# A change to a kernel

A Trainium2 kernel in Tile. Each change is traced through the code before it is run; then its result is given, and at the end why.

## The inputs

From the reference program:

~~~python
D_MODEL = 2048
BATCH = 1
SEQ = 256
DEPTH = 1
GRID_W = 64
WIN_H = 8
WIN_W = 16
Q_BLOCK = 128
HEAD_DIM = 128
NA_WIDTH = D_MODEL // 2
NA_HEADS = NA_WIDTH // HEAD_DIM
SSM_WIDTH = D_MODEL // 4
SSM_CH = 16
SSM_GROUPS = SSM_WIDTH // SSM_CH
SSM_STATE = 64
MEM_WIDTH = D_MODEL // 4
MEM_HEADS = 4
MEM_HEAD_DIM = MEM_WIDTH // MEM_HEADS
N_MEM = 256
MIX_WIDTH = NA_WIDTH + SSM_WIDTH + MEM_WIDTH
IN_WIDTH = 3 * NA_WIDTH + SSM_WIDTH + MEM_WIDTH
D_FF = 4 * D_MODEL
EPS = 1e-6
DT_MIN = 1e-3
DT_MAX = 1e-1
LAM_RE_MAX = -1e-4
kernel_name = "hybrid_natten_s5_memory_block"
_first_inputs = setup_inputs
_narrow_inputs = setup_inputs
~~~

The reference program's inputs, by name, type and shape:

~~~text
x: float32 [1, 256, 2048]
mem: float32 [1, 256, 2048]
norm_mix_pre: float32 [1, 2048]
w_in: float32 [1, 2048, 4096]
na_rpb: float32 [1, 8, 15, 31]
ssm_lam_re: float32 [1, 2, 32, 64]
ssm_lam_im: float32 [1, 2, 32, 64]
ssm_log_dt: float32 [1, 2, 32]
ssm_b_re: float32 [1, 2, 32, 64, 16]
ssm_b_im: float32 [1, 2, 32, 64, 16]
ssm_c_re: float32 [1, 2, 32, 16, 64]
ssm_c_im: float32 [1, 2, 32, 16, 64]
ssm_d: float32 [1, 32, 16]
w_glu: float32 [1, 512, 512]
b_glu: float32 [1, 512]
mem_norm: float32 [1, 2048]
w_mem_kv: float32 [1, 2048, 1024]
out_norm_na: float32 [1, 1024]
out_norm_ssm: float32 [1, 512]
out_norm_mem: float32 [1, 512]
w_out: float32 [1, 2048, 2048]
norm_mix_post: float32 [1, 2048]
norm_mlp_pre: float32 [1, 2048]
w_ff1: float32 [1, 2048, 8192]
w_ff2: float32 [1, 8192, 2048]
norm_mlp_post: float32 [1, 2048]
~~~

## The kernel

This version passes the check below. Parts that the changes do not touch are left out, as marked.

~~~python
import math
from contextlib import ExitStack
import numpy as np
import concourse.bass as bass
import concourse.tile as tile
from concourse import mybir
from concourse._compat import with_exitstack
from concourse.masks import make_identity
F32 = mybir.dt.float32
F32R = mybir.dt.float32r
I32 = mybir.dt.int32
AF = mybir.ActivationFunctionType
# ... lines 13 to 16 left out
D = 2048
KT = D // 128
# ... lines 19 to 23 left out
MEMH = 4
EPS = 1e-6
LAM_RE_MAX = -1e-4
SCALE = 128 ** -0.5
MASKED = -3.0e38
# ... lines 29 to 35 stand in the diff
    def k_outer(m, cols, rows=KT):
        for k in range(rows):
            p.extend((m, k, c) for c in cols)
    def out_outer(m, cols, ks):
# ... lines 40 to 46 stand in the diff
            out_outer("w_in", (h, 8 + h), range(KT))
    out_outer("w_out", range(16), range(12, 16))
    for o in range(0, 16, 2):
        if o == 2 * GLU_AT:
            out_outer("w_glu", range(4), range(4))
        out_outer("w_out", (o, o + 1), range(8))
    out_outer("w_out", range(16), range(8, 12))
    for h in range(2):
        b = HALF * h
        if h == 0:
            k_outer("w_ff1", range(b, b + G1))
            out_outer("w_ff1", range(b + G1, b + HALF), range(KT))
        else:
            out_outer("w_ff1", range(b, b + HALF), range(KT))
        for o in range(4):
            for k in range(b, b + HALF):
                p.extend(("w_ff2", k, c) for c in range(4 * o, 4 * o + 4))
# ... lines 64 to 73 left out
def hybrid_kernel(ctx: ExitStack, tc: tile.TileContext, A: dict, out: bass.AP, dbg=None):
    nc = tc.nc
    ctx.enter_context(tc.manual_schedule())
    mult, add, sub = ALU.mult, ALU.add, ALU.subtract
    V, G, ACT, PE = nc.vector, nc.gpsimd, nc.scalar, nc.tensor
    const = ctx.enter_context(tc.tile_pool(name="const", bufs=1))
    wpool = ctx.enter_context(tc.tile_pool(name="wpool", bufs=3))
    small = ctx.enter_context(tc.tile_pool(name="small", bufs=4))
# ... lines 82 to 88 left out
    def tt(eng, o, a, b, op):
        eng.tensor_tensor(o, a, b, op=op)
    def stt(o, a, s, b, op0, op1):
        V.scalar_tensor_tensor(o, a, s, b, op0=op0, op1=op1)
    def ts(o, a, s1, op0, s2=None, op1=None, eng=None):
        if op1 is None:
            (eng or V).tensor_scalar(o, a, s1, None, op0=op0)
        else:
            (eng or V).tensor_scalar(o, a, s1, s2, op0=op0, op1=op1)
    def act(o, i, f=AF.Copy, **kw):
        ACT.activation(o, i, f, **kw)
    def split(h, l, src, g):
        act(h, src, AF.Copy, scale=g)
        stt(l, src, g, h.bitcast(F32), mult, sub)
    vecs = const.tile([128, NV], F32, name="vecs")
    ACT.dma_start(vecs, A["vecs"])
    lam = const.tile([128, 3, 32], F32, name="lam")
    ACT.dma_start(lam, A["lam"])
    ident = const.tile([128, 128], F32, name="ident")
# ... lines 108 to 142 stand in the diff
        cur, pos = -1, CH
        nd = nv = 0
    def w_dma(upto):
        while W.nd <= min(upto, NCHUNK - 1):
            c = W.nd
            for f in before_dma.pop(c, ()):
                f()
            W.raw[c] = wpool.tile([128, CH * 128], F32, name="wraw", tag="wraw", bufs=3)
            nc.sync.dma_start(W.raw[c], wsrc[c])
            W.nd += 1
    def w_conv(upto):
        while W.nv <= min(upto, NCHUNK - 1):
            c = W.nv
            w_dma(c)
            for f in before_conv.pop(c, ()):
                f()
            h = wpool.tile([128, CH * 128], F32R, name="wh", tag="wh", bufs=3)
            l = wpool.tile([128, CH * 128], F32R, name="wl", tag="wl", bufs=3)
# ... lines 161 to 169 stand in the diff
    def take(n):
        if W.pos == CH:
            if W.cur >= 0:
                del W.con[W.cur]
            W.cur += 1
# ... lines 175 to 181 stand in the diff
        return h[:, a:b], l[:, a:b]
    def mm3(o, wh, wl, xh, xl, start, stop):
        PE.matmul(o, wh, xh, start=start, stop=False, skip_group_check=True)
        PE.matmul(o, wh, xl, start=False, stop=False, skip_group_check=True)
        PE.matmul(o, wl, xh, start=False, stop=stop, skip_group_check=True)
# ... lines 187 to 190 left out
    def rms(srcs, inv, name, bank=att, bcast=True):
        p = bank()
        for t in range(2):
            for i, s in enumerate(srcs):
                PE.matmul(p[:, t:t + 1], s[:, t * 128:(t + 1) * 128], ones[:, 0:1], start=(i == 0),
                          stop=(i == len(srcs) - 1), skip_group_check=True)
# ... lines 197 to 211 stand in the diff
            try:
# ... lines 213 to 226 stand in the diff
    a2 = A2.enter_context(tc.tile_pool(name="a2", bufs=1, side="right"))
    xH = a1.tile([128, KT, 256], F32R, name="xH", tag="x16", bufs=2)
    xL = a1.tile([128, KT, 256], F32R, name="xL", tag="x16", bufs=2)
    xst, mst = {}, {}
    sums = {}
    def stage_in(store, src, k0, k1):
        q = k0 // 4
        if q not in store:
            store[q] = a1.tile([128, 4, 256], F32, name="xst", tag="xst", bufs=2)
# ... lines 236 to 242 stand in the diff
        act(q, src, AF.Square, **kw)
        tt(G, sums[name], sums[name], q, add)
    def x_prep(k):
        src = xst[k // 4][:, k % 4, :]
        split(xH[:, k, :], xL[:, k, :], src, col(V_PRE, k))
        sumsq("x", src)
    memS = {}
    def m_prep(k):
        src = mst[k // 4][:, k % 4, :]
        m = a1.tile([128, 2, 256], F32R, name="memS", tag="asb", bufs=4)
        memS[k] = m
        split(m[:, 0, :], m[:, 1, :], src, col(V_MEM, k))
        sumsq("m", src)
    for k0, k1 in ((0, 1), (1, 2), (2, 4), (4, 8), (8, 12), (12, 16)):
        before_dma.setdefault(k0, []).append(lambda k0=k0, k1=k1: stage_in(xst, A["xT"], k0, k1))
    for k0 in range(0, 16, 4):
        before_dma.setdefault(14 + k0, []).append(lambda k0=k0: stage_in(mst, A["memT"], k0, k0 + 4))
    for k in range(KT):
        before_conv.setdefault(k, []).append(lambda k=k: x_prep(k))
        before_conv.setdefault(16 + k, []).append(lambda k=k: m_prep(k))
    n32 = [0]
    def t32(name):
        return const.tile([128, 32], F32, name=name)
    lr, th, r2, lbr, lbi, cfr, cfi = (t32(n) for n in ("lr", "th", "r2", "lbr", "lbi", "cfr", "cfi"))
    pw = const.tile([128, 7, 2, 32], F32, name="pw")
    def s32(name):
        return small.tile([128, 32], F32, name=name, tag=name, bufs=1)
    def exp32(o, x):
        t, n, r, p = s32("et"), s32("en"), s32("er"), s32("ep")
        ni = small.tile([128, 32], I32, name="eni", tag="eni", bufs=1)
        ts(t, x, -87.0, ALU.max, 88.0, ALU.min)
        ts(n, t, 1.4426950408889634, mult, 12582912.0, add)
        ts(n, n, -12582912.0, add)
        stt(r, n, -0.693359375, t, mult, add)
        stt(r, n, 2.12194440054690583e-4, r, mult, add)
        ts(p, r, 1.0 / 5040, mult)
        for c in (1.0 / 720, 1.0 / 120, 1.0 / 24, 1.0 / 6, 0.5, 1.0):
            stt(p, p, c, r, add, mult)
        ts(n, n, 127.0, add, 8388608.0, mult)
        V.tensor_copy(ni, n)
        stt(o, p, 1.0, ni.bitcast(F32), add, mult)
    def lam_task():
# ... lines 285 to 326 stand in the diff
        pc, psn = c, s
        for l in range(7):
            a, b = pw[:, l, 0, :], pw[:, l, 1, :]
            tt(V, t, psn, psn, mult)
# ... lines 331 to 338 stand in the diff
        tt(V, t, li, li, mult)
        tt(V, den, den, t, add)
        V.reciprocal(den, den)
        ts(r, lbr, -1.0, add)
        tt(V, a, r, lr, mult)
        tt(V, b, lbi, li, mult)
        tt(V, a, a, b, add)
        tt(V, cfr, a, den, mult)
        tt(V, a, lbi, lr, mult)
# ... lines 348 to 354 stand in the diff
    def load_b(ut):
        bpad[ut] = a2.tile([128, 2, 2, 4, 32], F32, name="bpad", tag="bpad", bufs=1)
        nc.sync.dma_start(bpad[ut], A["b"][:, ut])
    def load_c(ut):
# ... lines 359 to 364 stand in the diff
        load_b(ut)
        w = W1[ut] = a2.tile([128, 2, 2, 4, 64], F32, name="W1", tag="W1", bufs=1)
        b = bpad[ut]
        for d in range(2):
            ob = w[:, d, :, :, 32:64] if d == 0 else w[:, d, :, :, 0:32]
            ol = w[:, d, :, :, 0:32] if d == 0 else w[:, d, :, :, 32:64]
            t = a2.tile([128, 2, 4, 32], F32, name="pt", tag="pt", bufs=1)
            for (o, s, r_, i_) in ((ob, b[:, d], cfr, cfi), (ol, ob, lbr, lbi)):
                tt(V, t, s, bc4(i_, d, ut)[:, None].to_broadcast([128, 2, 4, 32]), mult)
# ... lines 374 to 380 stand in the diff
            for c in range(2):
                for h in range(2):
# ... lines 383 to 389 stand in the diff
        cc = CC[ut] = a2.tile([128, 2, 2, 2, 4, 32], F32, name="CC", tag="CC", bufs=1)
        for d in range(2):
            C, L = cc[:, d, 0], cc[:, d, 1]
            G.tensor_copy(C[:, 0], c[:, d, 0])
            ts(C[:, 1], c[:, d, 1], -1.0, mult, 0.0, add, eng=G)
            t = a2.tile([128, 2, 4, 32], F32, name="pt2", tag="pt2", bufs=1)
            tt(G, t, C, bc4(lbi, d, ut)[:, None].to_broadcast([128, 2, 4, 32]), mult)
# ... lines 397 to 403 stand in the diff
        p = att()
        w, cc = W1[ut], CC[ut]
        for d in range(2):
            for q in range(4):
                b = (32, 64) if d == 0 else (0, 32)
                for c in range(2):
                    PE.matmul(p[32 * q:32 * q + 32, d * 32:d * 32 + 32], w[:, d, c, q, b[0]:b[1]],
                              cc[:, d, 0, c, q, :], start=(c == 0), stop=(c == 1), skip_group_check=True,
                              tile_position=(0, 32 * q))
        for q in range(4):
            r = slice(32 * q, 32 * q + 32)
            act(BD[r, :, r], p[r, 0:64].rearrange("p (a b) -> p a b", a=2))
        stt(BD, ident[:, None, :].to_broadcast([128, 2, 128]), col(V_D, ut), BD, mult, add)
    def table(ut, d):
        T = TAB[ut, d] = a2.tile([128, 2, 4, 128], F32, name="tab", tag="tab", bufs=2)
        t = a2.tile([128, 2, 4, 64], F32, name="tabt", tag="tabt", bufs=1)
        G.memset(T[:, 0, :, 0:1], 1.0)
        G.memset(T[:, 1, :, 0:1], 0.0)
        for l in range(7):
            k = 1 << l
            def p(c):
                return pw[:, l, c, idx(ut, d)][:, None, :, None].to_broadcast([128, 2, 4, k])
            E, O = T[:, :, :, 0:k], T[:, :, :, k:2 * k]
            tt(G, t[:, :, :, 0:k], E, p(1), mult)
# ... lines 428 to 436 stand in the diff
        X = big()
        X5 = X.rearrange("p (h c s m) -> p h c s m", h=2, c=2, s=2)
        for c in range(2):
            for q in range(4):
                h = 64 * (q % 2)
                PE.matmul(X5[:, q % 2, c, q // 2, :], W1T[ut][h:h + 64, d, c, q // 2, :], U2[h:h + 64, 2 * ut + q // 2, :],
                          start=True, stop=True, skip_group_check=True)
        T = TAB[ut, d]
        AB = a2.tile([128, 2, 2, 512], F32, name="AB", tag="AB", bufs=2)
        a, b = AB[:, 0], AB[:, 1]
        a4 = a.rearrange("p c (q m) -> p c q m", q=4)
        b4 = b.rearrange("p c (q m) -> p c q m", q=4)
        for c in range(2):
            Xc = X5[:, :, c].rearrange("p h s m -> p s h m")
            tt(V, a4[:, c].rearrange("p (s h) m -> p s h m", s=2), Xc,
# ... lines 452 to 461 stand in the diff
                z = a[:, c, q * 128:(q + 1) * 128]
                if d:
# ... lines 464 to 483 stand in the diff
                      stop=False, skip_group_check=True)
        for i in range(2):
            for d in range(2):
                lam_c = (d == 0) == (i == 0)
# ... lines 488 to 491 left out
                                  CC[ut][:, d, 1 if lam_c else 0, c, q, :], HH[ut, d][:, c, q, h0:h0 + n],
                                  start=False, stop=(d == 1 and c == 1), skip_group_check=True,
                                  tile_position=(0, 32 * q))
        y = a2.tile([128, 256], F32, name="gy", tag="gy", bufs=1)
# ... lines 496 to 529 stand in the diff
        yHL["L"] = a2.tile([128, 4, 256], F32R, name="yL", tag="AB", bufs=2)
        half = const.tile([128, 1], F32, name="half")
# ... lines 532 to 540 stand in the diff
                      skip_group_check=True)
        P = a1.tile([128, 2, 256], F32, name="P", tag="asb", bufs=4)
        Pf = P.rearrange("p a b -> p (a b)")
        if bias is None:
            ts(Pf, p, -SCALE, mult)
        else:
            stt(Pf, p, -SCALE, bias.rearrange("p a b -> p (a b)"), mult, sub)
        mn = small.tile([128, 2], F32, name="mn", tag="mn")
        sm = small.tile([128, 2], F32, name="sm", tag="sm")
        V.tensor_reduce(mn, P, axis=AX.X, op=ALU.min)
        for t in range(2):
            act(P[:, t, :], P[:, t, :], AF.Exp, bias=mn[:, t:t + 1], scale=-1.0, accum_out=sm[:, t:t + 1])
# ... lines 553 to 559 stand in the diff
                PE.transpose(p[:, kt * 256 + t * 128:kt * 256 + (t + 1) * 128], P[:, t, kt * 128:(kt + 1) * 128],
# ... lines 561 to 567 stand in the diff
                      skip_group_check=True)
        if gcol is None:
            act(hl, p[:, 0:256])
# ... lines 571 to 582 stand in the diff
    def g0out(o):
# ... lines 584 to 601 stand in the diff
                s = uT[32 * q:32 * q + 32, :, i * 128:(i + 1) * 128]
                if i:
                    act(o, s)
# ... lines 605 to 635 stand in the diff
    memt = []
    def mem_task():
        rt, rb = st_rx["mt"], st_rx["mb"]
# ... lines 639 to 656 stand in the diff
        biasT[h] = a1.tile([128, 2, 256], F32, name="bias", tag="xst", bufs=2)
        nc.sync.dma_start(biasT[h], A["bias"][h])
    for g in range(2):
        pv2 = [acc(), acc()]
        for k in range(KT):
            wh, wl = take(4)
            for t in range(2):
                s = slice(t * 128, (t + 1) * 128)
                mm_tok(pv2[t], xH[:, k, s], xL[:, k, s], wh, wl, start=(k == 0), stop=(k == KT - 1))
        vt = a1.tile([128, 2, 512], F32, name="v", tag="v", bufs=2)
        for t in range(2):
            act(vt[:, t, :], pv2[t], AF.Copy, scale=rsX[:, t:t + 1])
        for h in range(4 * g, 4 * g + 4):
            load_bias(h)
            pp = acc()
            for j in range(2):
                for k in range(KT):
# ... lines 674 to 698 stand in the diff
        pp = acc()
        for j in range(2):
            for k in range(4):
                wh, wl = take(1)
                mm3(pp[:, j * 256:(j + 1) * 256], wh, wl, mixm[:, 0, k, :], mixm[:, 1, k, :], start=(k == 0),
                    stop=(k == 3))
        tt(V, acc1[:, o:o + 2, :], pp.rearrange("p (a b) -> p a b", a=2),
           st_rx["mo"][:, None, :].to_broadcast([128, 2, 256]), mult)
    drain(nf)
    mixs = {}
    def glu():
# ... lines 710 to 716 left out
        def fin():
            hb = const.tile([128, 4], F32, name="hb")
            ts(hb, vecs[:, V_BGLU:V_BGLU + 4], 0.5, mult)
            g4 = const.tile([128, 4], F32, name="g4")
            ts(g4, vecs[:, V_SSM:V_SSM + 4], 0.25, mult)
            for o in range(4):
                t = a2.tile([128, 256], F32, name="gt", tag="gt", bufs=1)
                act(t, pz[o // 2][:, (o % 2) * 256:(o % 2) * 256 + 256], AF.Tanh, bias=hb[:, o:o + 1], scale=0.5)
# ... lines 725 to 742 stand in the diff
            drain(st)
            gl = glu()
        pp = acc()
        for j in range(2):
            for k in range(8):
                wh, wl = take(1)
                mm3(pp[:, j * 256:(j + 1) * 256], wh, wl, mixn[:, 0, k, :], mixn[:, 1, k, :], start=(k == 0),
                    stop=(k == 7))
        t = a1.tile([128, 2, 256], F32, name="wt", tag="asb", bufs=4)
# ... lines 752 to 757 stand in the diff
        pp = acc()
        for j in range(2):
            for k in range(4):
                wh, wl = take(1)
# ... lines 762 to 767 left out
        else:
            q = a1.tile([128, 2, 256], F32, name="sq2", tag="asb", bufs=4)
            act(q, a, AF.Square)
            if o < 14:
                tt(G, s2, s2, q, add)
            else:
                last.append(q)
        for j in range(2):
            if o < 14:
                act(acc1[:, o + j, :], acc1[:, o + j, :], AF.Copy, scale=col(V_POST, o + j))
# ... lines 778 to 780 left out
    x1 = bp.tile([128, KT, 256], F32, name="x1")
    for k in range(0, KT, 4):
        nc.sync.dma_start(x1[:, k:k + 4, :], A["xT"][:, k:k + 4, :])
    hH = bp.tile([128, KT, 256], F32R, name="hH")
    hL = bp.tile([128, KT, 256], F32R, name="hL")
    q = last[0]
    r1, b1 = run(rms([s2[:, 0, :], s2[:, 1, :], q[:, 0, :], q[:, 1, :]], 1.0 / D, "r1"))
    for j in (14, 15):
        act(acc1[:, j, :], acc1[:, j, :], AF.Copy, scale=col(V_POST, j))
# ... lines 790 to 798 left out
    pg = [acc() for _ in range(4)] + [att(), att()] + [big()]
    def g1out(o):
        return (pg[o // 2] if o < 12 else pg[6])[:, (o % 2) * 256:(o % 2) * 256 + 256]
    for k in range(KT):
        if 0 < k < KT - 2:
            h_prep(k + 2)
        for o in range(G1):
            wh, wl = take(1)
            mm3(g1out(o), wh, wl, hH[:, k, :], hL[:, k, :], start=(k == 0 and o % 2 == 0), stop=(k == KT - 1))
# ... lines 808 to 815 left out
    def load_g3(o):
        g3t[o] = cp.tile([128, 512], F32, name="g3", tag="g3", bufs=2)
        nc.sync.dma_start(g3t[o], A["g3"][:, o * 512:(o + 1) * 512].to_broadcast([128, 512]))
    fs = small.tile([128, 2, 4], F32, name="fs", bufs=1)
    def f_evac(src, o):
# ... lines 821 to 823 left out
        tt(V, f, r, r, mult)
        act(pair2(fH, o), r, AF.Square)
        tt(V, pair2(fL, o), f, pair2(fH, o).bitcast(F32), sub)
    def g1_evac():
# ... lines 828 to 834 stand in the diff
            if k == 0:
                act(s3, x1[:, 0, :], AF.Square)
            else:
                q = cp.tile([128, 256], F32, name="sq3", tag="sq3", bufs=1)
                act(q, x1[:, k, :], AF.Square)
                tt(G, s3, s3, q, add)
            if k % 2 == 1:
                p = att()
                for t in range(2):
                    for j in range(2):
# ... lines 845 to 861 stand in the diff
                    wh, wl = take(1)
                    mm3(pp[:, j * 256:(j + 1) * 256], wh, wl, hH[:, k, :], hL[:, k, :], start=(k == 0),
                        stop=(k == KT - 1))
            f_evac(pp, o)
        if half == 0:
            drain(xt)
        for o in range(4):
# ... lines 869 to 877 left out
            for t in range(2):
                if half == 0:
                    act(facc[:, t, c], po[t])
                else:
# ... lines 882 to 884 left out
                    if o < 3:
                        tt(G, facc[:, t, c], facc[:, t, c], g3t[o][:, :], mult)
# ... lines 887 to 889 left out
    rt = st_rx["r2"]
    r22, r24, v, r = (small.tile([128, 2], F32, name=n, bufs=1) for n in ("r22", "r24", "fv", "fr2"))
    tt(V, r22, rt, rt, mult)
    tt(V, r24, r22, r22, mult)
# ... lines 894 to 900 stand in the diff
        tt(V, facc[:, t, c], facc[:, t, c], g3t[o][:, :], mult)
    for t in range(2):
        for o in range(4):
            c = slice(o * 512, (o + 1) * 512)
            stt(facc[:, t, c], facc[:, t, c], r[:, t:t + 1], x1t[:, t, c], mult, add)
# ... lines 906 to 911 left out
def arrange(inputs):
    I = {k: np.asarray(v) for k, v in inputs.items()}
    f = lambda n: I[n][0]
    def fmajor(a):
        return np.ascontiguousarray(a.T.reshape(KT, 128, a.shape[0]).transpose(1, 0, 2))
    def cols(v):
        return v.reshape(-1, 128).T
    A = {}
    A["w"] = stream({n: f(n) for n in ("w_in", "w_mem_kv", "w_glu", "w_out", "w_ff1", "w_ff2")})
    A["xT"] = fmajor(I["x"][0][PERM])
    A["memT"] = fmajor(I["mem"][0])
    A["vecs"] = np.ascontiguousarray(np.concatenate(
        [cols(f(n)) for n in ("norm_mix_pre", "mem_norm", "out_norm_na", "out_norm_ssm", "out_norm_mem",
                              "norm_mix_post", "norm_mlp_pre", "b_glu")] + [cols(f("ssm_d").reshape(-1))], axis=1))
# ... lines 926 to 953 left out
def kernel(**inputs):
    import concourse.bacc as bacc
    from concourse.bass_utils import run_bass_kernel_spmd
# ... lines 957 to 966 left out
~~~

## The check

Each version is built for the chip and then run in the instruction-level simulator with its race detector on. The run must end, and the outputs must be finite and agree with the reference within bounds. A version can fail by a data race, a semaphore race, a deadlock, NaN or inf, wrong values, a read of memory that it has not written, or a refusal by the build. The simulator fills memory that was never written with NaN and refuses most reads of bytes that still belong to an earlier tile. Tile gives a tile its slot at its first write; tiles of one tag take their slots in the order in which the code first writes them, while other ready work may be reordered; a deadlock over slots is found when the kernel is built. The race detector takes semaphore waits and drains, with what follows from them, as order. Queue order serves between TensorE's matmuls and transposes, except in the row-tile case below; on another engine it does not order a compute instruction's write after an earlier compute instruction's read, whatever the distance. It also counts as data races, when nothing orders them, two engines on one PSUM bank and 32-partition quadrant, reads included; two matmuls from different row tiles of one tiling mode into one bank and quadrant; and two Pool instructions in which different Q7 cores both read or both write the same 16 partitions, the cores being counted from each operand's start partition. A wait on an engine's compute instruction covers its earlier compute instructions. Most reads of SBUF or PSUM bytes last written under another tensor's name are refused, padding included.

## Change 1, to the kernel above

~~~diff
--- before.py
+++ after.py
@@ -29,7 +29,7 @@
 CH = 8
 G1 = 14
 HALF = DFF // 2 // 128
-GLU_AT = 5
+GLU_AT = 4
 V_PRE, V_MEM, V_NA, V_SSM, V_MO, V_POST, V_MLP, V_BGLU, V_D, NV = 0, 16, 32, 40, 44, 48, 64, 80, 84, 88
 def plan():
     p = []
@@ -40,7 +40,10 @@
         for c in cols:
             p.extend((m, k, c) for k in ks)
     k_outer("w_in", list(range(24, 28)) + list(range(28, 32)))
-    k_outer("w_mem_kv", range(8))
+    k_outer("w_mem_kv", range(8), KT - 2)
+    for cols in (range(4), range(4, 8)):
+        for k in range(KT - 2, KT):
+            p.extend(("w_mem_kv", k, c) for c in cols)
     for g in range(2):
         k_outer("w_in", range(16 + 4 * g, 20 + 4 * g))
         for h in range(4 * g, 4 * g + 4):
@@ -108,35 +111,48 @@
     make_identity(nc, ident)
     ones = const.tile([128, 2], F32, name="ones")
     G.memset(ones, 1.0)
-    mhalf = const.tile([128, 2], F32, name="mhalf")
-    G.memset(mhalf, -0.5)
     def col(base, i=0):
         return vecs[:, base + i:base + i + 1]
     tasks = []
-    credit = [0.0]
-    TICK = 2650.0
-    def spawn(gen, first=False):
-        tasks.insert(0, gen) if first else tasks.append(gen)
+    room = [0.0, 0.0]
+    TICK, CAP = 2600.0, 5000.0
+    def dv(n, k=1):
+        return k * (100 + 1.04 * n)
+    def pl(n, k=1):
+        return k * (130 + 2.25 * n)
+    def spawn(gen, pri=1):
+        i = sum(1 for t in tasks if t[0] <= pri)
+        tasks.insert(i, (pri, gen))
         return gen
-    def step(g):
+    def live(gen):
+        return any(t[1] is gen for t in tasks)
+    def step(gen):
         try:
-            credit[0] -= next(g) or 0.0
+            c = next(gen) or ()
+            d, p, e = (tuple(c) + (0, 0, 0))[:3]
+            room[0] += e - d
+            room[1] += e - p
         except StopIteration:
-            tasks.remove(g)
-    def tick(conv):
-        credit[0] = min(credit[0] + TICK - conv, 4000.0)
-        for g in list(tasks):
-            if credit[0] <= 0:
+            tasks[:] = [t for t in tasks if t[1] is not gen]
+    def tick(d, p):
+        room[0] = min(room[0] + TICK - d, CAP)
+        room[1] = min(room[1] + TICK - p, CAP)
+        for _, g in list(tasks):
+            if room[0] <= 0 or room[1] <= 0:
                 break
             step(g)
     def drain(g):
-        while g in tasks:
+        while live(g):
             step(g)
+    def wait_for(g):
+        while live(g):
+            yield ()
     wsrc = A["w"]
     NCHUNK = wsrc.shape[0]
     AHEAD, PREF = 2, 3
     before_dma, before_conv = {}, {}
-    on_pool = set(range(24, 104, 4))
+    pool_share = [False]
+    on_pool = {}
     class W:
         raw = {}
         con = {}
@@ -161,9 +177,10 @@
             r = W.raw.pop(c)
             n = CH * 128
             cuts = [0, 256, n] if c == 0 else [0, n]
+            on_pool[c] = pool_share[0] and room[1] > 2300.0 and room[0] < 3000.0
             for a, b in zip(cuts, cuts[1:]):
                 act(h[:, a:b], r[:, a:b])
-                tt(G if c in on_pool else V, l[:, a:b], r[:, a:b], h[:, a:b].bitcast(F32), sub)
+                tt(G if on_pool[c] else V, l[:, a:b], r[:, a:b], h[:, a:b].bitcast(F32), sub)
             W.con[c] = (h, l)
             W.nv += 1
             w_dma(c + PREF)
@@ -175,7 +192,7 @@
             W.pos = 0
             w_conv(W.cur + AHEAD)
             if W.cur > 0:
-                tick(0.0 if W.cur + AHEAD in on_pool else 1262.0)
+                tick(0.0 if on_pool.get(W.cur + AHEAD) else 1200.0, 2400.0 if on_pool.get(W.cur + AHEAD) else 0.0)
         h, l = W.con[W.cur]
         a, b = W.pos * 128, (W.pos + n) * 128
         W.pos += n
@@ -197,15 +214,17 @@
         v = small.tile([128, 2], F32, name="rv", tag="rv")
         ts(v, p[:, 0:2], inv, mult, EPS, add)
         r = const.tile([128, 2], F32, name="rs_" + name)
-        newton(r, v)
-        yield 1000
+        rsqrt(r, v)
+        yield 2200, 0, 400
         if not bcast:
             return r, None
-        b = const.tile([128, 256], F32, name="rb_" + name, tag="rb", bufs=4)
+        yield ()
+        b = const.tile([128, 256], F32, name="rb_" + name, tag="rb", bufs=3)
         for t in range(2):
             PE.matmul(p[:, 256 + t * 128:256 + (t + 1) * 128], r[:, t:t + 1].to_broadcast([128, 128]), ident,
                       start=True, stop=True, skip_group_check=True)
         act(b, p[:, 256:512])
+        yield 0, 0, 400
         return r, b
     def run(g):
         while True:
@@ -213,14 +232,17 @@
                 next(g)
             except StopIteration as e:
                 return e.value
-    def newton(r, v):
+    def rsqrt(r, v):
+        h = small.tile([128, 2], I32, name="rh", tag="rh")
         y = small.tile([128, 2], F32, name="ry", tag="ry")
         t = small.tile([128, 2], F32, name="rt", tag="rt")
-        tt(G, y, v, mhalf, ALU.pow)
-        tt(V, t, y, y, mult)
-        tt(V, t, t, v, mult)
-        ts(t, t, -0.5, mult, 1.5, add)
-        tt(V, r, y, t, mult)
+        ts(h, v.bitcast(I32), 1, ALU.logical_shift_right)
+        ts(y.bitcast(I32), h, -1.0, mult, 1597463007.0, add)
+        for i in range(4):
+            tt(V, t, y, y, mult)
+            tt(V, t, t, v, mult)
+            ts(t, t, -0.5, mult, 1.5, add)
+            tt(V, r if i == 3 else y, y, t, mult)
     A1 = ExitStack()
     A2 = ExitStack()
     a1 = A1.enter_context(tc.tile_pool(name="a1", bufs=1, side="left"))
@@ -236,7 +258,7 @@
         nc.sync.dma_start(store[q][:, k0 - 4 * q:k1 - 4 * q, :], src[:, k0:k1, :])
     def sumsq(name, src, eng=None, **kw):
         if name not in sums:
-            sums[name] = a1.tile([128, 256], F32, name="sum_" + name, tag="sums", bufs=3)
+            sums[name] = a1.tile([128, 256], F32, name="sum_" + name, tag="sums", bufs=2)
             act(sums[name], src, AF.Square, **kw)
             return
         q = a1.tile([128, 256], F32, name="sq", tag="sq", bufs=2)
@@ -285,42 +307,47 @@
         LR, LI, LD = lam[:, 0, :], lam[:, 1, :], lam[:, 2, :]
         dt, mag = s32("dt"), s32("mag")
         exp32(dt, LD)
-        yield 3500
+        yield 2500,
         ts(lr, LR, LAM_RE_MAX, ALU.min)
         tt(V, mag, lr, dt, mult)
         exp32(mag, mag)
-        yield 3500
+        yield 2800,
         tt(V, th, LI, dt, mult)
         k, r, y, sn, cs = s32("k"), s32("r"), s32("y"), s32("sn"), s32("cs")
-        ts(k, th, 1.0 / (2 * math.pi), mult, 12582912.0, add)
+        ts(k, th, 2 / math.pi, mult, 12582912.0, add)
         ts(k, k, -12582912.0, add)
-        stt(r, k, -6.28125, th, mult, add)
-        stt(r, k, -1.93500518798828125e-3, r, mult, add)
-        stt(r, k, -(2 * math.pi - 6.28125 - 1.93500518798828125e-3), r, mult, add)
-        ts(r, r, 0.5, mult)
+        stt(r, k, -1.5703125, th, mult, add)
+        stt(r, k, -4.837512969970703125e-4, r, mult, add)
+        stt(r, k, -(math.pi / 2 - 1.5703125 - 4.837512969970703125e-4), r, mult, add)
         tt(V, y, r, r, mult)
-        sc = [(-1.0) ** i / math.factorial(2 * i + 1) for i in range(7)]
-        cc = [(-1.0) ** i / math.factorial(2 * i) for i in range(8)]
-        ts(sn, y, sc[6], mult)
+        sc = [(-1.0) ** i / math.factorial(2 * i + 1) for i in range(6)]
+        cc = [(-1.0) ** i / math.factorial(2 * i) for i in range(7)]
+        ts(sn, y, sc[5], mult)
+        for i in range(4, 0, -1):
+            stt(sn, sn, sc[i], y, add, mult)
+        tt(V, sn, sn, r, mult)
+        tt(V, sn, sn, r, add)
+        ts(cs, y, cc[6], mult)
         for i in range(5, 0, -1):
-            stt(sn, sn, sc[i], y, add, mult)
-        stt(sn, sn, 1.0, r, add, mult)
-        ts(cs, y, cc[7], mult)
-        for i in range(6, 0, -1):
             stt(cs, cs, cc[i], y, add, mult)
         ts(cs, cs, 1.0, add)
-        yield 5000
-        tt(V, cs, cs, sn, mult)
-        ts(cs, cs, 2.0, mult)
-        tt(V, sn, sn, sn, mult)
-        ts(sn, sn, -2.0, mult, 1.0, add)
-        c, s, t = sn, cs, y
-        tt(V, k, c, c, mult)
-        tt(V, t, s, s, mult)
-        tt(V, k, k, t, add)
-        ts(k, k, -0.5, mult, 1.5, add)
-        tt(V, c, c, k, mult)
-        tt(V, s, s, k, mult)
+        yield 3500,
+        q, c, s, t = s32("q"), s32("c"), s32("s"), s32("t")
+        ts(q, k, 0.25, mult, 12582912.0, add)
+        ts(q, q, -12582912.0, add)
+        stt(k, q, -4.0, k, mult, add)
+        tt(V, q, k, k, mult)
+        ts(y, q, 1.0, ALU.is_equal)
+        tt(V, k, k, y, mult)
+        ts(y, q, 0.0, ALU.is_equal)
+        ts(q, q, 4.0, ALU.is_equal)
+        tt(V, y, y, q, sub)
+        tt(V, c, cs, y, mult)
+        tt(V, t, sn, k, mult)
+        tt(V, c, c, t, sub)
+        tt(V, s, sn, y, mult)
+        tt(V, t, cs, k, mult)
+        tt(V, s, s, t, add)
         tt(V, lbr, mag, c, mult)
         tt(V, lbi, mag, s, mult)
         tt(V, r2, mag, mag, mult)
@@ -331,8 +358,17 @@
             tt(V, a, pc, pc, mult)
             tt(V, a, a, t, sub)
             stt(b, pc, 2.0, psn, mult, mult)
+            if l == 0:
+                tt(V, k, a, a, mult)
+                tt(V, t, b, b, mult)
+                tt(V, k, k, t, add)
+                ts(k, k, -0.5, mult, 1.5, add)
+                tt(V, a, a, k, mult)
+                tt(V, b, b, k, mult)
             pc, psn = a, b
-        yield 9000
+            if l in (0, 3):
+                yield 3000,
+        yield 1600,
         den, a, b = k, s32("ca"), s32("cb")
         li = LI
         tt(V, den, lr, lr, mult)
@@ -348,7 +384,7 @@
         tt(V, b, r, li, mult)
         tt(V, a, a, b, sub)
         tt(V, cfi, a, den, mult)
-        yield 3000
+        yield 2200,
     def idx(ut, d):
         return slice(ut * 8 + d * 4, ut * 8 + d * 4 + 4)
     bpad, cpad = {}, {}
@@ -359,6 +395,7 @@
         cpad[ut] = a2.tile([128, 2, 2, 4, 32], F32, name="cpad", tag="cpad", bufs=1)
         nc.sync.dma_start(cpad[ut], A["c"][:, ut])
     W1, W1T, CC, TAB, HH = {}, {}, {}, {}, {}
+    TABOK = set()
     def bc4(x, d, ut):
         return x[:, idx(ut, d)][:, :, None].to_broadcast([128, 4, 32])
     def prep_b(ut):
@@ -374,7 +411,8 @@
                 tt(V, o, s, bc4(r_, d, ut)[:, None].to_broadcast([128, 2, 4, 32]), mult)
                 tt(V, o[:, 0], o[:, 0], t[:, 1], sub)
                 tt(V, o[:, 1], o[:, 1], t[:, 0], add)
-                yield 1500
+                yield 2 * dv(256) + 2 * dv(128),
+        yield ()
         wt = W1T[ut] = a2.tile([128, 2, 2, 2, 128], F32, name="W1T", tag="W1T", bufs=2)
         for d in range(2):
             p = att()
@@ -383,7 +421,7 @@
                     PE.transpose(p[:, (2 * c + h) * 128:(2 * c + h + 1) * 128],
                                  w[:, d, c, 2 * h:2 * h + 2, :].rearrange("p a b -> p (a b)"), ident)
             act(wt[:, d].rearrange("p a b c -> p (a b c)"), p)
-        yield 0
+            yield 0, 0, 440
     def prep_c(ut):
         load_c(ut)
         c = cpad[ut]
@@ -397,7 +435,7 @@
             tt(G, L, C, bc4(lbr, d, ut)[:, None].to_broadcast([128, 2, 4, 32]), mult)
             tt(G, L[:, 0], L[:, 0], t[:, 1], add)
             tt(G, L[:, 1], L[:, 1], t[:, 0], sub)
-            yield 0
+            yield 0, 1000 + 2 * pl(256) + 2 * pl(128)
     BD = const.tile([128, 2, 128], F32, name="BD")
     G.memset(BD, 0.0)
     def k0(ut):
@@ -428,9 +466,10 @@
             tt(G, O, E, p(0), mult)
             tt(G, O[:, 0], O[:, 0], t[:, 1, :, 0:k], sub)
             tt(G, O[:, 1], O[:, 1], t[:, 0, :, 0:k], add)
-            if l in (4, 5):
-                yield 0
-        yield 0
+            if l in (3, 4, 5):
+                yield 0, {3: 2800, 4: 1200, 5: 2200}[l]
+        yield 0, 4100
+        TABOK.add((ut, d))
     uT = a2.tile([128, 4, 256], F32, name="uT")
     U2 = a2.tile([128, 8, 128], F32, name="U2")
     def unit(ut, d):
@@ -452,10 +491,10 @@
                T[:, 0].rearrange("p (s h) m -> p s h m", s=2), mult)
             tt(V, b4[:, c].rearrange("p (s h) m -> p s h m", s=2), Xc,
                T[:, 1].rearrange("p (s h) m -> p s h m", s=2), mult)
-        yield 2500
+        yield dv(512, 4), 0, 1750
         tt(V, a[:, 0], a[:, 0], b[:, 1], add if d == 0 else sub)
         tt(V, a[:, 1], a[:, 1], b[:, 0], sub if d == 0 else add)
-        yield 1450
+        yield dv(512, 2),
         for q in range(4):
             i = ut * 8 + d * 4 + q
             for c in range(2):
@@ -464,20 +503,18 @@
                     z = z[:, ::-1]
                 V.tensor_tensor_scan(z, r2[:, i:i + 1].to_broadcast([128, 128]), z, 0.0, op0=mult, op1=add)
             if q == 1:
-                yield 1300
-        yield 1300
+                yield dv(130, 4),
+        yield dv(130, 4),
         Hd = HH[ut, d] = a2.tile([128, 2, 4, 128], F32, name="H", tag="H", bufs=2)
         tt(V, Hd, a4, T[:, 0][:, None].to_broadcast([128, 2, 4, 128]), mult)
         tt(G, b4, a4, T[:, 1][:, None].to_broadcast([128, 2, 4, 128]), mult)
-        yield 1262
+        yield dv(1024), pl(1024)
         tt(G, Hd[:, 0], Hd[:, 0], b4[:, 1], sub if d == 0 else add)
         tt(G, Hd[:, 1], Hd[:, 1], b4[:, 0], add if d == 0 else sub)
-        yield 0
+        yield 0, pl(512, 2)
     yg = a2.tile([128, 4, 256], F32, name="yg")
     yHL = {}
     def ssm_out(ut):
-        k0(ut)
-        yield 800
         p = att()
         for i in range(2):
             PE.matmul(p[:, i * 128:(i + 1) * 128], BD[:, i, :], uT[:, ut, i * 128:(i + 1) * 128], start=(i == 0),
@@ -496,34 +533,38 @@
         t = a2.tile([128, 256], F32, name="gt", tag="gt", bufs=1)
         act(y, p[:, 0:256])
         act(t, p[:, 0:256], AF.Square)
-        yield 0
+        yield 0, 0, 2500
         ts(t, t, 0.044715, mult, 1.0, add, eng=G)
         tt(G, t, t, y, mult)
         act(t, t, AF.Tanh, scale=math.sqrt(2.0 / math.pi))
-        yield 0
+        yield 0, pl(256, 2)
         stt(yg[:, ut, :], t, 1.0, y, add, mult)
         if dbg:
             dbg(f"y{ut}", y)
-        yield 550
+        yield dv(256),
     ssm_done = []
+    def tab_task():
+        for ut in range(4):
+            for d in range(2):
+                yield from table(ut, d)
     def ssm_task():
         yield from prep_b(0)
-        yield from table(0, 0)
         while not ssm_done:
-            yield 0
+            yield ()
         for ut in range(4):
             yield from prep_c(ut)
             for d in range(2):
-                n = ut * 2 + d + 1
-                tb = table(n // 2, n % 2) if n < 8 else iter(())
-                for c in unit(ut, d):
-                    next(tb, None)
-                    yield c
-                for _ in tb:
-                    yield 0
+                while (ut, d) not in TABOK:
+                    yield ()
+                yield from unit(ut, d)
+                if d == 0:
+                    k0(ut)
+                    yield 500, 0, 600
+            nx = prep_b(ut + 1) if ut < 3 else iter(((), ()))
+            for c in (next(nx), next(nx)):
+                yield c
             yield from ssm_out(ut)
-            if ut + 1 < 4:
-                yield from prep_b(ut + 1)
+            yield from nx
         yield from ssm_fin()
     def ssm_fin():
         yHL["H"] = a2.tile([128, 4, 256], F32R, name="yH", tag="AB", bufs=2)
@@ -532,9 +573,10 @@
         V.memset(half, 0.5)
         for ut in range(4):
             split(yHL["H"][:, ut, :], yHL["L"][:, ut, :], yg[:, ut, :], half)
-            yield 550
+            yield dv(256),
     def att_task(qk, vt, bias, hl, name, gcol):
         q, k = qk[:, 0, :], qk[:, 1, :]
+        yield ()
         p = att()
         for t in range(2):
             PE.matmul(p[:, t * 256:(t + 1) * 256], q[:, t * 128:(t + 1) * 128], k, start=True, stop=True,
@@ -553,7 +595,8 @@
         V.reciprocal(sm, sm)
         for t in range(2):
             ts(P[:, t, :], P[:, t, :], sm[:, t:t + 1], mult)
-        yield 2400
+        yield 2 * dv(512) + 700, 0, 860
+        yield ()
         p = att()
         for kt in range(2):
             for t in range(2):
@@ -561,7 +604,7 @@
                              ident)
         PT = a1.tile([128, 2, 256], F32, name="PT", tag="asb", bufs=4)
         act(PT.rearrange("p a b -> p (a b)"), p)
-        yield 0
+        yield 0, 0, 440
         p = att()
         for kt in range(2):
             PE.matmul(p[:, 0:256], vt[:, kt, :], PT[:, kt, :], start=(kt == 0), stop=(kt == 1),
@@ -571,12 +614,15 @@
         else:
             split(hl[0], hl[1], p[:, 0:256], gcol)
         sumsq(name, p[:, 0:256])
-        yield 550 if gcol is not None else 0
-    lt = spawn(lam_task())
-    st = spawn(ssm_task())
+        yield dv(256) if gcol is not None else 0, pl(256), 860
+    def first():
+        yield from lam_task()
+        spawn(tab_task(), 8)
+        yield from ssm_task()
+    st = spawn(first(), 9)
     st_rx = {}
     def rx_task():
-        yield 0
+        yield ()
         st_rx["t"], st_rx["b"] = yield from rms([sums["x"]], 1.0 / D, "x", acc)
     pu = big()
     pq = [att(), att()]
@@ -584,18 +630,19 @@
         return pu[:, o * 256:(o + 1) * 256] if o < 4 else pq[(o - 4) // 2][:, (o % 2) * 256:(o % 2) * 256 + 256]
     for k in range(KT):
         if k == 14:
-            rx = spawn(rx_task(), first=True)
+            rx = spawn(rx_task(), pri=1)
         for o in range(8):
             wh, wl = take(1)
             mm3(g0out(o), wh, wl, xH[:, k, :], xL[:, k, :], start=(k == 0 and o % 2 == 0), stop=(k == KT - 1))
-    qkm = [a1.tile([128, 2, 256], F32, name=f"qkm{h}", tag="qk", bufs=4) for h in range(MEMH)]
+    qkm = a1.tile([128, MEMH, 2, 256], F32, name="qkm")
     drain(rx)
     def g0_evac():
         b = st_rx["b"]
         tt(V, uT, pu.rearrange("p (a b) -> p a b", a=4), b[:, None, :].to_broadcast([128, 4, 256]), mult)
-        for h in range(MEMH):
-            tt(V, qkm[h][:, 0, :], pq[h // 2][:, (h % 2) * 256:(h % 2) * 256 + 256], b, mult)
-        yield 3300
+        for j in range(2):
+            tt(V, qkm[:, 2 * j:2 * j + 2, 0, :], pq[j].rearrange("p (a b) -> p a b", a=2),
+               b[:, None, :].to_broadcast([128, 2, 256]), mult)
+        yield dv(1024) + dv(512, 2),
         for q in range(4):
             for i in range(2):
                 o = U2[64 * (q % 2) + 32 * i:64 * (q % 2) + 32 * i + 32, q // 2:8:2, :]
@@ -605,31 +652,41 @@
                 else:
                     V.tensor_copy(o, s)
             if q == 1:
-                yield 800
+                yield dv(300, 2),
         ssm_done.append(1)
         if dbg:
             dbg("uT", uT.rearrange("p a b -> p (a b)"))
-        yield 800
-    ge = spawn(g0_evac(), first=True)
+        yield dv(300, 2),
+    ge = spawn(g0_evac(), pri=1)
     def rm_task():
-        yield 0
+        yield ()
         st_rx["mt"], st_rx["mb"] = yield from rms([sums["m"]], 1.0 / D, "m")
     pk = [acc(), acc()]
     pv = [acc(), acc()]
-    for k in range(KT):
-        if k == 14:
-            rm = spawn(rm_task(), first=True)
+    def mem_k(k):
         for o in range(4):
             wh, wl = take(1)
             m = memS[k]
             mm3(pk[o // 2][:, (o % 2) * 256:(o % 2) * 256 + 256], wh, wl, m[:, 0, :], m[:, 1, :],
                 start=(k == 0 and o % 2 == 0), stop=(k == KT - 1))
+    def mem_v(k):
         wh, wl = take(4)
+        m = memS[k]
         for t in range(2):
             s = slice(t * 128, (t + 1) * 128)
             mm_tok(pv[t], m[:, 0, s], m[:, 1, s], wh, wl, start=(k == 0), stop=(k == KT - 1))
+    for k in range(KT):
+        if k == 14:
+            rm = spawn(rm_task(), pri=1)
+        if k < KT - 2:
+            mem_k(k)
+            mem_v(k)
+    for f in (mem_k, mem_v):
+        for k in range(KT - 2, KT):
+            f(k)
     drain(ge)
     drain(rm)
+    pool_share[0] = True
     mixm = a1.tile([128, 2, MEMH, 256], F32R, name="mixm")
     yna = a1.tile([128, NAH, 256], F32, name="yna")
     rsX, rbX = st_rx["t"], st_rx["b"]
@@ -639,18 +696,16 @@
         vm = a1.tile([128, 2, 512], F32, name="v", tag="v", bufs=2)
         for t in range(2):
             act(vm[:, t, :], pv[t], AF.Copy, scale=rt[:, t:t + 1])
-        yield 1000
         for j in range(2):
-            for h in (2 * j, 2 * j + 1):
-                tt(V, qkm[h][:, 1, :], pk[j][:, (h % 2) * 256:(h % 2) * 256 + 256], rb, mult)
-        yield 1900
+            tt(V, qkm[:, 2 * j:2 * j + 2, 1, :], pk[j].rearrange("p (a b) -> p a b", a=2),
+               rb[:, None, :].to_broadcast([128, 2, 256]), mult)
+        yield dv(512, 2),
         for h in range(MEMH):
-            yield from att_task(qkm[h], vm[:, :, h * 128:(h + 1) * 128], None, (mixm[:, 0, h, :], mixm[:, 1, h, :]),
+            yield from att_task(qkm[:, h], vm[:, :, h * 128:(h + 1) * 128], None, (mixm[:, 0, h, :], mixm[:, 1, h, :]),
                                 "mo", col(V_MO, h))
         r, b = yield from rms([sums["mo"]], 1.0 / 512, "mo")
         st_rx["mo"] = b
-        yield 800
-    mt = spawn(mem_task(), first=True)
+    mt = spawn(mem_task(), pri=1)
     naT = []
     biasT = {}
     def load_bias(h):
@@ -674,25 +729,22 @@
                     wh, wl = take(1)
                     mm3(pp[:, j * 256:(j + 1) * 256], wh, wl, xH[:, k, :], xL[:, k, :], start=(k == 0),
                         stop=(k == KT - 1))
-            qk = a1.tile([128, 2, 256], F32, name="qk", tag="qk", bufs=4)
+            qk = a1.tile([128, 2, 256], F32, name="qk", tag="qk", bufs=2)
             tt(V, qk, pp.rearrange("p (a b) -> p a b", a=2), rbX[:, None, :].to_broadcast([128, 2, 256]), mult)
             hh = h % 4
             naT.append(spawn(att_task(qk, vt[:, :, hh * 128:(hh + 1) * 128], biasT[h], yna[:, h, :], "na", None),
-                             first=True))
+                             pri=1))
     drain(mt)
     acc1 = a1.tile([128, 16, 256], F32, name="acc1", tag="x16", bufs=2)
     mixn = a1.tile([128, 2, NAH, 256], F32R, name="mixn", tag="x16", bufs=2)
     def na_fin():
-        for t in naT:
-            while t in tasks:
-                yield 0
         for h in range(NAH):
+            yield from wait_for(naT[h])
             split(mixn[:, 0, h, :], mixn[:, 1, h, :], yna[:, h, :], col(V_NA, h))
-            yield 550
+            yield dv(256),
         r, b = yield from rms([sums["na"]], 1.0 / 1024, "na")
         st_rx["na"] = b
-        yield 800
-    nf = spawn(na_fin(), first=True)
+    nf = spawn(na_fin(), pri=1)
     def pair2(ap, o):
         return ap[:, o:o + 2, :].rearrange("p a b -> p (a b)")
     for o in range(0, 16, 2):
@@ -725,18 +777,18 @@
                 stt(yg[:, o, :], t, 1.0, yg[:, o, :], add, mult)
                 sumsq("s", yg[:, o, :], scale=0.25)
                 if o % 2:
-                    yield 1100
+                    yield dv(256, 2), pl(256, 2)
+            yield ()
             r, b = yield from rms([sums["s"]], 1.0 / 512, "s")
-            yield 800
             mixs["H"] = a2.tile([128, 4, 256], F32R, name="mixsH", tag="AB", bufs=2)
             mixs["L"] = a2.tile([128, 4, 256], F32R, name="mixsL", tag="AB", bufs=2)
             for o in range(4):
                 tt(V, yg[:, o, :], yg[:, o, :], b, mult)
                 split(mixs["H"][:, o, :], mixs["L"][:, o, :], yg[:, o, :], g4[:, o:o + 1])
-                yield 1100
+                yield dv(256, 2),
             if dbg:
                 dbg("ys", yg.rearrange("p a b -> p (a b)"))
-        return spawn(fin(), first=True)
+        return spawn(fin(), pri=1)
     gl = None
     for o in range(0, 16, 2):
         if o == 2 * GLU_AT:
@@ -752,6 +804,7 @@
         tt(V, t, pp.rearrange("p (a b) -> p a b", a=2), st_rx["na"][:, None, :].to_broadcast([128, 2, 256]), mult)
         tt(G, acc1[:, o:o + 2, :], acc1[:, o:o + 2, :], t, add)
     drain(gl)
+    pool_share[0] = False
     last = []
     s2 = a1.tile([128, 2, 256], F32, name="s2")
     for o in range(0, 16, 2):
@@ -828,7 +881,7 @@
         for o in range(0, G1, 2):
             src = pg[o // 2][:, 0:512]
             f_evac(src, o)
-            yield 1500
+            yield dv(512, 2),
     s3 = cp.tile([128, 256], F32, name="s3")
     def x1_task():
         for k in range(KT):
@@ -845,17 +898,16 @@
                         PE.transpose(p[:, t * 256 + j * 128:t * 256 + (j + 1) * 128],
                                      x1[:, k - 1 + j, t * 128:(t + 1) * 128], ident)
                 act(x1t[:, :, (k - 1) * 128:(k + 1) * 128], p.rearrange("p (t n) -> p t n", t=2))
-                yield 300
+                yield 0, pl(256, 2), 440
         rt, _ = yield from rms([s3], 1.0 / D, "r2", bcast=False)
         st_rx["r2"] = rt
-        yield 800
-    ge = spawn(g1_evac())
+    ge = spawn(g1_evac(), 2)
     for half in range(2):
         o0 = G1 if half == 0 else 0
         for o in range(o0, HALF, 2):
             if half == 0 and o == o0 + 4:
                 drain(ge)
-                xt = spawn(x1_task())
+                xt = spawn(x1_task(), 3)
             pp = acc()
             for j in range(2):
                 for k in range(KT):
@@ -894,7 +946,7 @@
     V.tensor_reduce(v, fs, axis=AX.X, op=add)
     tt(V, v, v, r24, mult)
     ts(v, v, 1.0 / D, mult, EPS, add)
-    newton(r, v)
+    rsqrt(r, v)
     tt(V, r, r, r22, mult)
     o, c = 3, slice(3 * 512, 4 * 512)
     for t in range(2):
~~~

### Trace

**1. Hunks in order.**
- `GLU_AT` 5→4. `plan()` and the consumer loops reorder the last two k rows of `w_mem_kv`.
- `mhalf` is dropped. `credit` becomes two budgets, `room[0]` (VectorE) and `room[1]` (Pool). Tasks carry a priority, and `tick` steps each task at most once.
- `on_pool` becomes a dynamic dict.
- `rms` yields more often, and tag `rb` goes 4→3. `newton` becomes `rsqrt`, with an int32 tile `rh`.
- Tag `sums` goes 3→2.
- `lam_task` gets new trigonometry with temporaries `q,c,s,t`.
- `prep_b` and `prep_c` get new yields.
- `table` gets new yields and `TABOK.add`.
- `ssm_out` loses `k0`. A new `tab_task` builds all eight tables. `ssm_task` waits on `TABOK`.
- `qkm` becomes one tile, and tag `qk` goes 4→2.
- Attention tasks and the tails of the kernel get new yields and priorities.

**2. Weight order.** `k_outer("w_mem_kv", range(8), KT - 2)` gives rows 0..13 with columns 0..7. Then come columns 0..3 for k=14,15, and columns 4..7 for k=14,15. The consumer calls `mem_k(k); mem_v(k)` for k<14, then `for f in (mem_k, mem_v)` over 14,15. `take(1)` four times matches columns 0..3, and `take(4)` matches 4..7. The four-column takes start at position 0 or 4 of a chunk, so none straddles one. `GLU_AT` is read by both `plan()` and `if o == 2 * GLU_AT`, so those two agree.

**3. `rsqrt`.** Does the integer arithmetic hold? `h` is the bit pattern shifted by one, about 5.3e8 for a value near 1. The second `ts` converts it to fp32, negates it and adds 1597463007. The Vector page gives fp32 internals, exact only below 2^24, so the seed loses at most about the low 64 units. Relative to a 23-bit mantissa that is negligible. Four Newton steps from a 3.5% error reach fp32 precision. Trip i=3 writes `r`. `y` is first written through its own int32 view, so it is the same tensor, and no byte is read unwritten.

**4. `lam_task`.** k = round(2θ/π) and r = θ − kπ/2. Then `q` = round(k/4) and k becomes k−4q, in {−2..2}. With k²: `y` = (k²==1), sn's factor is k·y, and cs's factor is (k²==0)−(k²==4). For k=2: c = −cs, s = −sn, correct. For k=1: c = −sn, s = cs, correct. `t` is written before it is read, and `s32("t")` has its own tag. The values hold.

**5. Tags `rb` and `sums`.** The `rb` order is x, m, mo, na, s, r1. `na` reuses m's slot, after `drain(mt)`. `na_fin` runs `wait_for(naT[h])` for all heads first, and the last read of `rbX` precedes the spawn of head 7. `s` reuses x's slot. `r1` follows the `w_out` loop that reads mo. For `sums`, mo and na come after `drain(rx)` and `drain(rm)`. Neither blocks.

**6. The att banks during g0.** `pq = [att(), att()]` is held through g0. `pg` uses four acc, two att and one big, and with 8 banks that suggests att has two slots, although the pool lines are left out. Can `prep_b`'s `att()` be issued inside g0? Each tick gives 2600−1200 = 1400, and there are 15 ticks. `lam_task` steps cost 2500, 2800, 3500, 3000, 3000, 1600, 2200 and land on ticks 1, 2, 4, 7, 9, 11, 12. Tick 14 runs rx's empty step and the first `prep_b` step; on the way `first()` executes `spawn(tab_task(), 8)`. Tick 15 goes to rx. Three more `prep_b` steps and a `yield ()` precede `att()`, and `ge` at priority 1 goes first from chunk 16. So `pq` is read by `g0_evac` before that `att()`.

**7. `tab_task` against tag `tab`.** `T = TAB[ut, d] = a2.tile(..., tag="tab", bufs=2)` has two slots. Formerly table n was advanced beside `unit` n−1, never more than one ahead. Now `for ut ... for d ...: yield from table(ut, d)` has no wait on a unit. `TABOK` makes the unit wait for its table, not the reverse. Can table (1,0) start before unit (0,0) is issued?

Ticks continue from step 6, with VectorE room about −199 after `drain(rx)` and Pool room at its 5000 cap.
- Ticks 16, 17, 18: `ge` costs 2430, 824, 824. The room ends negative each time, and nothing else runs.
- Tick 19: `ge` ends, having set `ssm_done`. tab step 1 costs 2800 and leaves Pool at 2200; `prep_b` takes step 2.
- Tick 20: tab 1200, Pool 3600; `prep_b` step 3.
- Tick 21: Pool capped at 5000, tab 2200, Pool 2800; `prep_b` step 4.
- Tick 22: Pool 5000, tab 4100, Pool 900; `prep_b` at `yield ()`.
- Tick 23: Pool 3500. (0,0) enters `TABOK`, and table (0,1) starts for 2800. `prep_b` issues its first transposes, and each room gains 440.
- Tick 24: tab 1200; the second transposes.
- Tick 25: Pool 5000, tab 2200. Then `prep_c(0)` d=0 costs 1000+2·706+2·418 = 3248, leaving Pool about −448.
- Tick 26: Pool 2152, tab 4100, Pool about −1948; the loop breaks before `ssm_task`.
- Tick 27: Pool about 652. tab resumes: (0,1) enters `TABOK`, then table (1,0) begins and emits `G.memset(T[:, 0, :, 0:1], 1.0)`.

At tick 27 `ssm_task` still stands inside `prep_c(0)`, with d=1 and the whole of unit (0,0) ahead. `rm` appears only at chunk 30, so nothing perturbs the count earlier.

**8. Following the third table.** Its first write needs a slot. Both belong to TAB[0,0] and TAB[0,1]. TAB[0,0] is released after its last accessors, which are in unit (0,0): `tt(V, Hd, a4, T[:, 0]...)` and `tt(G, b4, a4, T[:, 1]...)`. The latter is a Pool instruction issued after the memset. `tc.manual_schedule()` stands at the kernel's head. If it keeps the written order, the Pool queue holds the memset in front of the instruction that would free its slot; the remaining `prep_c` work on Pool is also behind. Then nothing on Pool overtakes. That is a closed cycle over slots.

Could reordering rescue it? Unit (0,0) has no data dependence on table (1,0), so a scheduler free to move the ready Pool work ahead would escape. The printed line asks for a manual schedule, and its exact rule is not printed. This is the one remaining doubt.

**9. Remaining places.** `qkm` is one tile outside tag `qk`. Head h's `qk` is read in the second step of its attention task. Heads arrive four chunks apart, with priority 1, so two slots look adequate. `prep_b(ut+1)` starts before `ssm_out(ut)` and rewrites `W1`; `k0(ut)`, its last reader, was issued after d=0. `rms` holds one att bank across yields, while the other att users release theirs before yielding. These close.

**10. Weighing.** The arithmetic and the stream order hold. The fault met first is `tab_task` running ahead: a third `tab` tile is written on Pool before the first unit's Pool reader is issued, with two slots. The forecast is a slot deadlock found at the build, with the doubt resting on how far the manual schedule may reorder.

Verdict before the run: it deadlocks (chance of passing: 17 in 100).

### Result

The version deadlocked.

~~~text
DeadlockException: Deadlock detected!
Tile tab_1350 (needed by I-1352, InstMemset from kernel.py::458) is waiting for a slot of tag 'tab' (without tag= or offset=, a tile's tag is its name) of pool 'a2' (bufs=2); all of that tag's slots are held by tab_1008, tab_1175.
Tile wraw_1567 (needed by I-1568, InstDMACopy from kernel.py::167) is waiting for a slot of tag 'wraw' (without tag= or offset=, a tile's tag is its name) of pool 'wpool' (bufs=3); all of that tag's slots are held by wraw_1432, wraw_1460, wraw_1494.
If the tiles on a line above must be live at the same time, raise bufs= for their tag or give some of them another tag.
  line 1014, in kernel: with tile.TileContext(nc) as tc:
~~~

## Trying a fix

Steps 7 and 8 found it: tab_1350, needed by memset I-1352, is table (1,0); tab_1008 and tab_1175 are (0,0) and (0,1), filling bufs=2. The wraw_1567 line likely follows from the stalled Pool. Starts need gating on units, and drain must step the awaited tasks.

~~~diff
--- before.py
+++ after.py
@@ -144,5 +144,8 @@
     def drain(g):
         while live(g):
-            step(g)
+            for _, t in list(tasks):
+                step(t)
+                if t is g:
+                    break
     def wait_for(g):
         while live(g):
@@ -397,4 +400,5 @@
     W1, W1T, CC, TAB, HH = {}, {}, {}, {}, {}
     TABOK = set()
+    TABFREE = set()
     def bc4(x, d, ut):
         return x[:, idx(ut, d)][:, :, None].to_broadcast([128, 4, 32])
@@ -509,4 +513,5 @@
         tt(V, Hd, a4, T[:, 0][:, None].to_broadcast([128, 2, 4, 128]), mult)
         tt(G, b4, a4, T[:, 1][:, None].to_broadcast([128, 2, 4, 128]), mult)
+        TABFREE.add((ut, d))
         yield dv(1024), pl(1024)
         tt(G, Hd[:, 0], Hd[:, 0], b4[:, 1], sub if d == 0 else add)
@@ -547,4 +552,6 @@
         for ut in range(4):
             for d in range(2):
+                while ut and (ut - 1, d) not in TABFREE:
+                    yield ()
                 yield from table(ut, d)
     def ssm_task():
~~~

Table n now starts only after unit n-2 has issued both readers of its table, so two tab slots suffice. Drain steps tasks ahead of its target, so drain(st) also advances the tables and drain(nf) the heads; neither can spin. Remaining risks are the later order of bias, qk and PSUM slots under the two budgets, the integer seed, and the space total. The closed cycle is certain, the later pacing less so. Chance of passing: 70 in 100.

The patched version passed the check.

The run confirms that bounding the tables removes the slot deadlock and that the result checks right; nothing was run on a chip. The patch cures the fault and gives up only tables built further ahead than two slots allow. The wider `drain` was not tested alone. The forecast's "both readers of its table" is false: the unit also multiplies by `T[:, 0]` and `T[:, 1]` for each `c`; the patch marks the last two reads.

## Why change 1 failed

The deciding rule is the check's: a tile gets its slot at its first write, and tiles of one tag are first written in code order. With Pool's written order kept, a memset waiting for a slot cannot be passed by the reader that would free it. Before the change, table n was stepped inside unit n−1, so it was never more than one ahead.

On a chip. The build stops while the instructions are being ordered, so no program exists and nothing reaches a chip.

The trace in hindsight. Step 7 decided the case: both rooms, recounted, put the third table at tick 27, with d=1 of `prep_c(0)` still ahead and unit (0,0) not begun.

A slip in step 7: "Pool room at its 5000 cap". Tick 15 caps it at 5000, `rms` then adds 400, and `drain(rx)` another 400, so it stands at 5800; tick 16 caps it again, so the later numbers hold.

A slip in step 9: "the other att users release theirs before yielding". `pg` holds two att banks, and `g1_evac` yields several times before it has read them. It does no harm, since `drain(ge)` stands before `x1_task` is spawned.

Step 8's doubt, whether `tc.manual_schedule()` would let the reader pass the memset, is settled: it did not. Step 6's two att slots are inferred, because the pool lines are left out. Step 9's "two slots look adequate" for `qk` was a guess that the failing run did not test; the patched version passed with `bufs=2` kept for that tag.

To carry over. When a producer of tiles becomes its own task, count how many tiles it can first-write before the last reader of the oldest is written, and compare that with `bufs`. A flag that makes the consumer wait does not bound the producer.
